# A change to a kernel

A Trainium2 kernel in raw Bass. Each change is traced through the code before it is run; then its result is given, and at the end why.

## The inputs

From the reference program:

~~~python
D_MODEL = 1024
BATCH = 1
SEQ = 512
DEPTH = 2
CHUNK = 64
RMS_EPS = 1e-6
SSM_GROUP = 16
SSM_WIDTH = D_MODEL // 4
SSM_GROUPS = SSM_WIDTH // SSM_GROUP
SSM_STATE = 64
GMLP_HEADS = 4
GMLP_HEAD_DIM = 64
GMLP_WIDTH = GMLP_HEADS * GMLP_HEAD_DIM
GMLP_BLOCK = 128
ATT_HEADS = 8
ATT_HEAD_DIM = 64
ATT_WIDTH = ATT_HEADS * ATT_HEAD_DIM
KV_RANK = 128
IDX_HEADS = 4
IDX_DIM = 64
TOPK_MAX = 256
Q_BLOCK = 128
MIX_WIDTH = SSM_WIDTH + GMLP_WIDTH + ATT_WIDTH
IN_SIZES = (SSM_WIDTH, GMLP_WIDTH, GMLP_WIDTH, ATT_WIDTH, KV_RANK, IDX_HEADS * IDX_DIM, IDX_DIM, IDX_HEADS)
IN_WIDTH = sum(IN_SIZES)
IN_SPLITS = [sum(IN_SIZES[:i + 1]) for i in range(len(IN_SIZES) - 1)]
PEER_HEADS = 8
PEER_KEY_DIM = 128
PEER_N_KEYS = 128
PEER_N_EXPERTS = PEER_N_KEYS * PEER_N_KEYS
PEER_TOPK = 16
PEER_TOKEN_BLOCK = 128
kernel_name = "hybrid_s5_gmlp_dsa_peer_adaln"
~~~

The reference program's inputs, by name, type and shape:

~~~text
x: float32 [1, 512, 1024]
c: float32 [1, 1024]
norm1_g: float32 [2, 1024]
norm2_g: float32 [2, 1024]
w_mod: float32 [2, 1024, 6144]
b_mod: float32 [2, 6144]
w_in: float32 [2, 1024, 1732]
ssm_a_re_log: float32 [2, 16, 64]
ssm_a_im: float32 [2, 16, 64]
ssm_b_re: float32 [2, 16, 64, 16]
ssm_b_im: float32 [2, 16, 64, 16]
ssm_c_re: float32 [2, 16, 16, 64]
ssm_c_im: float32 [2, 16, 16, 64]
ssm_d: float32 [2, 256]
ssm_log_dt: float32 [2, 16]
ssm_w_glu: float32 [2, 256, 256]
ssm_b_glu: float32 [2, 256]
gmlp_w_sp: float32 [2, 4, 128, 128]
gmlp_b_sp: float32 [2, 4, 128]
kv_norm_g: float32 [2, 128]
w_uk: float32 [2, 8, 64, 128]
w_uv: float32 [2, 8, 128, 64]
w_out: float32 [2, 1024, 1024]
peer_w_q: float32 [2, 1024, 1024]
peer_k1: float32 [2, 128, 64]
peer_k2: float32 [2, 128, 64]
peer_u: float32 [2, 16384, 1024]
peer_v: float32 [2, 16384, 1024]
final_g: float32 [1024]
~~~

## The kernel

This version passes the check below. Parts that the changes do not touch are left out, as marked.

~~~python
import math
from contextlib import ExitStack
import concourse.bass as bass
from concourse import mybir
F32 = mybir.dt.float32
I32 = mybir.dt.int32
U32 = mybir.dt.uint32
ALU = mybir.AluOpType
ACT = mybir.ActivationFunctionType
AXX = mybir.AxisListType.X
D = 1024
T = 128
SEQ = 512
NB = SEQ // T
DEPTH = 2
KT = D // 128
EPS = 1e-6
IN_W = 1732
AH, AHD, RANK = 8, 64, 128
IH = 4
TOPK = 128
PH, PK, NKEY = 8, 16, 128
HK = PH * PK
NEXP = NKEY * NKEY
NR = 8
GB = 4
NBAT = HK // GB
AHEAD = NR // GB
NEG = -1e30
GONE = -3e38
GELU_A, GELU_S = 0.044715, math.sqrt(2.0 / math.pi)
C_V, C_Q, C_CKV, C_QI, C_KI, C_WI = 512, 768, 1280, 1408, 1664, 1728
GROUPS = [(0, 512), (512, 512), (1024, 512), (1536, IN_W - 1536)]
SHIFT1, SCALE1, GATE1, SHIFT2, SCALE2, GATE2 = range(6)
PACE = {
    "start": [3], "projected": [4, 5, 6, 7], "states": [8], "gated": [9],
    "picked": [10 + (r + 1) * 6 // 16 for r in range(16)],
    "heads": [16 + (3 * h + 1) // 4 for h in range(8)],
    "values": [22], "x1": [23], "h2": [25], "queries": [25],
    "routing": [26, 27, 28, 28, 29, 30],
}
def upto(stage, i=0):
    return PACE[stage][i]
NAMES = """x_in ss1 h_ready hT_ps hT_sb proj_ps proj_sb ki_cached bu_ps bu_used prods y_ps glu_in glu_th
yg_ready z_ps z_th vn_ready ckvn_ready g_ps mix_ready ckvT_ps ckv_cached sc_ps relu_sb qa_ps qa_sb
lg_ps lg_used nmax exp_done p_ready pt_ps pt_sb o_ps o_sb yc_ps yc_sb out_ps x1_ready ss2 h2_ready
h2T_ps h2T_sb pq_ps pq_sb s_ps top_ready gexp routed chain act_pre act_th w_ready diag_ready dots
mixed xn_ready x_stored x1_loaded x1_saved cc_exp crep_ready e_ready e_ps mod_ps mod_added params c_loaded w_l0 w_l1
gain_in state_re debug""".split()
def build(nc, A, out, debug=None):
    ctx = ExitStack()
    with ctx:
        def sb(name, cols, dt=F32, rows=128):
            return ctx.enter_context(nc.sbuf_tensor(name, [rows, cols], dt))
        def ps(name, cols):
            return ctx.enter_context(nc.psum_tensor(name, [128, cols], F32))
        ringU = [sb(f"ringU{i}", D) for i in range(NR)]
        ringV = [sb(f"ringV{i}", D) for i in range(NR)]
        wring = [sb(f"wring{i}", KT * 512) for i in range(2)]
        modb = sb("modb", 6 * D)
        wk = sb("wk", 4 * D)
        xs, hh, hT = sb("xs", D), sb("hh", D), sb("hT", D)
        mixT = sb("mixT", D)
        pr = sb("pr", 3 * 512 + 260)
        h2g, g2g = sb("h2g", D), sb("g2g", D)
        cosT, sinT = sb("cosT", D), sb("sinT", D)
        BBre, BBim = sb("BBre", 256), sb("BBim", 256)
        CCre, nCre, nCim = sb("CCre", 256), sb("nCre", 256), sb("nCim", 256)
        wglu, wuk, wuv, wsT = sb("wglu", 512), sb("wuk", 512), sb("wuv", 512), sb("wsT", 512)
        kT, kvg, bsp = sb("kT", 128), sb("kvg", 128), sb("bsp", 512, rows=1)
        ckv_all, ckvT_all, kiT_all = sb("ckv_all", 512), sb("ckvT_all", 512), sb("kiT_all", 512)
        nd0 = sb("nd0", 512)
        ident = sb("ident", 128)
        diag = sb("diag", GB * 128)
        ones = sb("ones", 64, rows=1)
        gate_w, gate_g = sb("gate_w", HK), sb("gate_g", HK)
        idx_w, idx_g = sb("idx_w", HK, U32), sb("idx_g", HK, U32)
        val, vix = sb("val", 256), sb("vix", 256, U32)
        cv, cpos = sb("cv", HK), sb("cpos", HK, U32)
        m8 = sb("m8", 8)
        sm = pr[:, 0:40 * 8]
        iota16 = sb("iota16", 16)
        cols = sb("cols", 64)
        it = sb("it", 16, I32)
        state = sb("state", 16)
        abat, atmp = sb("abat", 2 * GB), sb("atmp", 2 * GB)
        wbat = sb("wbat", 2 * GB)
        py = ps("py", D)
        pj = [ps("pj0", 512), ps("pj1", 512)]
        pw = ps("pw", 4 * 512)
        x_mid = nc.dram_tensor("x_mid", [SEQ, D], F32, kind="Internal").ap()
        x_mix = nc.dram_tensor("x_mix", [SEQ, D], F32, kind="Internal").ap()
        ux = A["peer_u"].rearrange("l e d -> (l e) d")
        vx = A["peer_v"].rearrange("l e d -> (l e) d")
        def col(i, n=1):
            return cols[:, i:i + n]
        SS1, RS1, SS2, RS2, B128, LIMP, PCOL, HALF, ODD = range(9)
        V5, R5, MU, DEN, NM, RD, WSC, DSK, BGH, CACT, EVEN = 9, 14, 19, 23, 31, 39, 47, 51, 53, 55, 63
        S = {n: ctx.enter_context(nc.semaphore(n)) for n in NAMES}
        nums = sorted(s.num for s in S.values())
        assert nums == list(range(nums[0], nums[0] + len(nums)))
        arrive = ctx.enter_context(nc.semaphore("arrive"))
        go = {e: ctx.enter_context(nc.semaphore("go_" + e)) for e in ("pool", "act", "pe", "dve")}
        landU = [ctx.enter_context(nc.semaphore(f"landU{i}")) for i in range(NR)]
        landV = [ctx.enter_context(nc.semaphore(f"landV{i}")) for i in range(NR)]
        consts = ctx.enter_context(nc.semaphore("consts"))
        LAND = 16 * HK // NR
        NPAR = 35
        def meet(eng, name):
            eng.drain().then_inc(arrive, 1)
            eng.wait_ge(go[name], 1)
            eng.sem_inc(go[name], -1)
# ... lines 113 to 118 left out
            leg(0, 0, True, None, 0)
            with eng.Fori(1, NB) as b:
                leg(0, b, True, (0, b - 1), (b - 1) * LAND)
            leg(1, 0, True, (0, NB - 1), (NB - 1) * LAND)
            with eng.Fori(1, NB) as b:
                leg(1, b, True, (1, b - 1), (b + (NB - 1)) * LAND)
            leg(1, 0, False, (1, NB - 1), (2 * NB - 1) * LAND)
        block = ctx.enter_context(nc.Block())
        def is_first(b):
            return isinstance(b, int) and b == 0
        @block.gpsimd
        def _(pool):
            pool.memset(ident[:, :], 0.0).then_inc(consts, 1)
            pool.memset(ones[:, :], 1.0).then_inc(consts, 1)
            pool.memset(ckv_all[:, :], 0.0).then_inc(consts, 1)
            pool.memset(ckvT_all[:, :], 0.0).then_inc(consts, 1)
            pool.memset(kiT_all[:, :], 0.0).then_inc(consts, 1)
            pool.iota(wk[:, 0:512].bitcast(I32), pattern=[[1, 512]], base=0, channel_multiplier=-1).then_inc(consts, 1)
            pool.iota(it[:, 0:1], pattern=[[0, 1]], base=0, channel_multiplier=1).then_inc(consts, 1)
            pool.iota(wk[:, 512:528].bitcast(I32), pattern=[[1, 16]], base=0, channel_multiplier=0).then_inc(consts, 1)
            pool.wait_ge(consts, 8)
            pool.affine_select(out=ident[:, :], in_=ident[:, :], compare_op=ALU.not_equal, fill=1.0,
                               base=0, pattern=[[-1, 128]], channel_multiplier=1).then_inc(consts, 1)
            def leg(l, b, mixers, g, before):
                def rows(ring, land, src, j, freed, idx):
                    for k in range(j * GB, (j + 1) * GB):
                        if k >= NR and g is not None:
                            pool.wait_ge(freed, k - NR + 1)
                        pool.indirect_dma_start(
                            out=ring[k % NR][:, :], out_offset=None, in_=src,
                            in_offset=bass.IndirectOffsetOnAxis(ap=idx[:, k % HK:k % HK + 1], axis=0),
                        ).then_inc(land[k % NR], 16)
                if g is not None:
                    rows(ringU, landU, ux, AHEAD, S["dots"], idx_g)
                    for j in range(AHEAD, NBAT):
                        if j + 1 < NBAT:
                            rows(ringU, landU, ux, j + 1, S["dots"], idx_g)
                        rows(ringV, landV, vx, j, S["mixed"], idx_g)
                if mixers:
                    pool.wait_ge(S["routed"], 1)
                    for j in range(NBAT, NBAT + AHEAD):
                        rows(ringU, landU, ux, j, S["dots"], idx_w)
                    for j in range(NBAT, NBAT + AHEAD):
                        rows(ringV, landV, vx, j, S["mixed"], idx_w)
                meet(pool, "pool")
            legs(pool, leg)
        @block.scalar
        def _(a):
            def leg(l, b, mixers, g, before):
                done = [0]
                def gathered(n):
                    if g is None:
                        return
                    while done[0] < n:
                        j = done[0]
                        if j < NBAT:
                            a.wait_ge(S["act_pre"], j + 1)
                            a.activation(atmp[:, (j % 2) * GB:(j % 2 + 1) * GB], atmp[:, (j % 2) * GB:(j % 2 + 1) * GB],
                                         ACT.Tanh, scale=GELU_S).then_inc(S["act_th"], 1)
                        if j >= 1:
                            a.wait_ge(S["w_ready"], j)
                            for k in range((j - 1) * GB, j * GB):
                                if k >= GB:
                                    a.wait_ge(S["mixed"], k - GB + 1)
                                a.activation(diag[:, (k % GB) * 128:(k % GB + 1) * 128], ident[:, :], ACT.Copy,
                                             scale=wbat[:, k % (2 * GB):k % (2 * GB) + 1]).then_inc(S["diag_ready"], 1)
                        done[0] += 1
                def copy(dst, src, sem):
                    a.activation(dst, src, ACT.Copy).then_inc(S[sem], 1)
                if mixers:
                    if is_first(b):
                        a.wait_ge(S["c_loaded"], 16)
                        a.activation(cols[:, EVEN - 8:EVEN], sm[:, 312:320], ACT.Exp, scale=-1.0).then_inc(S["cc_exp"], 1)
                    a.wait_ge(S["x_in"], 16)
                    if is_first(b):
                        gathered(2)
                        a.wait_ge(S["mod_added"], 24)
                    a.activation(hh[:, :], xs[:, :], ACT.Square, accum_out=col(SS1)).then_inc(S["ss1"], 1)
                    gathered(upto("start"))
                    for n in range(2):
                        a.wait_ge(S["hT_ps"], n + 1)
                        copy(hT[:, n * 512:(n + 1) * 512], pj[n][:, :], "hT_sb")
                    for n in range(4):
                        a.wait_ge(S["proj_ps"], n + 1)
                        wide = 512 if n < 3 else 260
                        copy(pr[:, n * 512:n * 512 + wide], pj[n % 2][:, 0:wide], "proj_sb")
                        if n < 3:
                            gathered(upto("projected", n))
                    copy(kiT_all[:, bass.ds(b * T, T)], pj[1][:, 128:256], "ki_cached")
                    gathered(upto("states"))
                    a.wait_ge(S["ckvT_ps"], 1)
                    copy(ckvT_all[:, bass.ds(b * T, T)], pj[1][:, 256:384], "ckv_cached")
                    copy(ckv_all[:, bass.ds(b * T, T)], wk[:, 1664:1792], "ckv_cached")
                    a.wait_ge(S["glu_in"], 1)
                    a.activation(wk[:, 256:512], wk[:, 256:512], ACT.Tanh, scale=GELU_S).then_inc(S["glu_th"], 1)
                    gathered(upto("gated"))
                    a.wait_ge(S["z_ps"], 1)
                    for j in range(2):
                        a.activation(wk[:, 512 + j * 128:640 + j * 128], pj[0][:, 256 + j * 128:384 + j * 128], ACT.Tanh,
                                     scale=0.5, bias=col(BGH + j)).then_inc(S["z_th"], 1)
                    for h in range(IH):
                        a.wait_ge(S["sc_ps"], h + 1)
                        a.activation(wk[:, 2048 + h * 512:2560 + h * 512], pw[:, h * 512:(h + 1) * 512],
                                     ACT.Relu).then_inc(S["relu_sb"], 1)
                    for n in range(2):
                        a.wait_ge(S["qa_ps"], n + 1)
                        a.activation(hh[:, n * 512:(n + 1) * 512], pj[n][:, :], ACT.Copy,
                                     scale=AHD ** -0.5).then_inc(S["qa_sb"], 1)
                    gathered(upto("picked", 15))
                    def evac_p(h):
                        a.wait_ge(S["pt_ps"], h + 1)
                        if h >= 2:
                            a.wait_ge(S["o_ps"], h - 1)
                        copy(hT[:, (h % 2) * 512:(h % 2 + 1) * 512], pj[h % 2][:, :], "pt_sb")
                        if h in (3, 7):
                            a.wait_ge(S["o_ps"], h + 1)
                            if h == 3:
                                a.wait_ge(S["mix_ready"], 2)
                            copy(pr[:, (h // 4) * 512:(h // 4 + 1) * 512], pw[:, 1024:1536], "o_sb")
                    for h in range(AH):
# ... lines 239 to 243 left out
                        if h >= 1:
                            evac_p(h - 1)
                        gathered(upto("heads", h))
                    evac_p(AH - 1)
                    a.wait_ge(S["yc_ps"], 1)
                    copy(mixT[:, 512:1024], pw[:, 1536:2048], "yc_sb")
                    gathered(upto("values"))
                    a.wait_ge(S["x1_ready"], 2)
                    gathered(upto("x1"))
                    a.activation(wk[:, 1024:2048], xs[:, :], ACT.Square, accum_out=col(SS2)).then_inc(S["ss2"], 1)
                    gathered(upto("h2"))
                    for n in range(2):
                        a.wait_ge(S["h2T_ps"], n + 1)
                        copy(hT[:, n * 512:(n + 1) * 512], pj[n][:, :], "h2T_sb")
                    for n in range(2):
                        a.wait_ge(S["pq_ps"], n + 1)
                        copy(pr[:, n * 512:(n + 1) * 512], pj[n][:, :], "pq_sb")
                        if n == 0:
                            gathered(upto("queries"))
                    gathered(upto("routing", 4))
                    a.wait_ge(S["top_ready"], 1)
                    a.activation(gate_w[:, :], gate_w[:, :], ACT.Exp).then_inc(S["gexp"], 1)
                gathered(NBAT + 1)
                meet(a, "act")
            legs(a, leg)
        @block.tensor
        def _(t):
            t.wait_ge(consts, 9)
            def leg(l, b, mixers, g, before):
                done = [0]
                def gathered(n):
                    if g is None:
                        return
                    while done[0] < n:
                        j = done[0]
                        if j >= 1:
                            for k in range((j - 1) * GB, j * GB):
                                t.wait_ge(S["diag_ready"], k + 1)
                                t.wait_ge(landV[k % NR], before + 16 * (k // NR + 1))
                                for c in range(2):
                                    mm = t.matmul(py[:, c * 512:(c + 1) * 512], diag[:, (k % GB) * 128:(k % GB + 1) * 128],
                                                  ringV[k % NR][:, c * 512:(c + 1) * 512], start=k == 0, stop=k == HK - 1)
                                mm.then_inc(S["mixed"], 1)
                        done[0] += 1
                def turn(dst, src, last=None):
                    m = t.transpose(dst, src, ident[:, :])
                    if last:
                        m.then_inc(S[last], 1)
                wn = [0]
                def weights():
                    n = wn[0]
                    wn[0] += 1
                    t.wait_ge(S[f"w_l{n % 2}"], 16 * (n // 2 + 1))
                    return wring[n % 2]
                if mixers:
                    if is_first(b):
                        t.wait_ge(S["e_ready"], 1)
                        for i in range(2):
                            turn(pw[:, i * 128:(i + 1) * 128], wk[:, 512 + i * 128:640 + i * 128])
                            turn(pw[:, 256 + i * 128:384 + i * 128], wk[:, 768 + i * 128:896 + i * 128])
                            turn(pw[:, 512 + i * 128:640 + i * 128], wk[:, 1280 + i * 128:1408 + i * 128])
                            turn(pw[:, 768 + i * 128:896 + i * 128], wk[:, 1536 + i * 128:1664 + i * 128])
                        for h in range(4):
                            turn(pw[:, 1024 + h * 128:1152 + h * 128], wk[:, 2048 + h * 128:2176 + h * 128])
                        turn(pw[:, 1536:1664], wk[:, 1792:1920], "e_ps")
                        t.wait_ge(S["crep_ready"], 1)
                        for n in range(12):
                            wt = weights()
                            if n >= 2:
                                t.wait_ge(S["mod_added"], n - 1)
                            for k in range(KT):
                                mm = t.matmul(pj[n % 2][:, :], mixT[:, k * 128:(k + 1) * 128], wt[:, k * 512:(k + 1) * 512],
                                              start=k == 0, stop=k == KT - 1)
                            mm.then_inc(S["mod_ps"], 1)
                            gathered(n // 4)
                    gathered(2)
                    t.wait_ge(S["h_ready"], 1)
                    for k in range(KT):
                        turn(pj[k // 4][:, (k % 4) * 128:(k % 4 + 1) * 128], hh[:, k * 128:(k + 1) * 128],
                             "hT_ps" if k % 4 == 3 else None)
                    t.wait_ge(S["hT_sb"], 2)
                    def across(dst, wt, gc, c0, width, last=None):
                        for k in range(KT):
                            mm = t.matmul(dst, wt[:, k * gc + c0:k * gc + c0 + width], hT[:, k * 128:(k + 1) * 128],
                                          start=k == 0, stop=k == KT - 1)
                        return mm
                    def along(dst, wt, gc, c0, width):
                        for k in range(KT):
                            mm = t.matmul(dst, hT[:, k * 128:(k + 1) * 128], wt[:, k * gc + c0:k * gc + c0 + width],
                                          start=k == 0, stop=k == KT - 1)
                        return mm
                    wt = weights()
                    for f in range(4):
                        mm = across(pj[0][:, f * 128:(f + 1) * 128], wt, 512, f * 128, 128)
                    mm.then_inc(S["proj_ps"], 1)
                    gathered(upto("projected", 0) - 1)
                    wt = weights()
                    along(pj[1][:, 0:256], wt, 512, 0, 256)
                    for f in range(2):
                        mm = across(pj[1][:, 256 + f * 128:384 + f * 128], wt, 512, 256 + f * 128, 128)
                    mm.then_inc(S["proj_ps"], 1)
                    t.wait_ge(S["proj_sb"], 1)
                    for ri, BB in enumerate((BBre, BBim)):
                        for j in range(2):
                            for q in range(4):
                                mm = t.matmul(pw[:, q * 512 + ri * 256 + j * 128:q * 512 + ri * 256 + (j + 1) * 128],
                                              BB[32 * q:32 * q + 32, j * 128:(j + 1) * 128],
                                              pr[32 * q:32 * q + 32, j * 128:(j + 1) * 128], start=True, stop=True)
                    mm.then_inc(S["bu_ps"], 1)
                    gathered(upto("projected", 1) - 1)
                    wt = weights()
                    for f in range(2):
                        across(pj[0][:, f * 128:(f + 1) * 128], wt, 512, f * 128, 128)
                    along(pj[0][:, 256:384], wt, 512, 256, 128)
                    across(pj[0][:, 384:512], wt, 512, 384, 128).then_inc(S["proj_ps"], 1)
                    gathered(upto("projected", 2) - 1)
                    wt = weights()
                    gc = GROUPS[3][1]
# ... lines 362 to 365 left out
                    along(pj[1][:, 256:260], wt, gc, 192, 4).then_inc(S["proj_ps"], 1)
                    gathered(upto("projected", 3) - 1)
                    t.wait_ge(S["prods"], 1)
                    t.wait_ge(S["proj_sb"], 3)
# ... lines 370 to 376 left out
                    mm.then_inc(S["y_ps"], 1)
                    gathered(upto("states") - 1)
                    t.wait_ge(S["vn_ready"], 1)
                    t.wait_ge(S["ki_cached"], 1)
# ... lines 381 to 387 left out
                    turn(pj[1][:, 256:384], wk[:, 1664:1792], "ckvT_ps")
                    gathered(upto("gated") - 1)
                    t.wait_ge(S["yg_ready"], 1)
                    for jo in range(2):
# ... lines 392 to 404 left out
                    for n in range(2):
# ... lines 406 to 409 left out
                        mm.then_inc(S["qa_ps"], 1)
                    gathered(upto("picked", 15) - 1)
                    t.wait_ge(S["relu_sb"], 4)
                    t.wait_ge(S["qa_sb"], 2)
                    def logits(h):
                        if h >= 2:
                            t.wait_ge(S["lg_used"], h - 1)
                        q = hh[:, (h % 2) * 512 + (h // 2) * 128:(h % 2) * 512 + (h // 2 + 1) * 128]
                        t.matmul(pw[:, (h % 2) * 512:(h % 2 + 1) * 512], q, ckvT_all[:, :],
                                 start=True, stop=True).then_inc(S["lg_ps"], 1)
                    def values(h):
                        t.wait_ge(S["p_ready"], h + 1)
                        if h >= 2:
# ... lines 423 to 433 left out
                    for h in range(AH):
                        logits(h)
                        if h >= 1:
                            values(h - 1)
                        gathered(upto("heads", h) - 1)
                    values(AH - 1)
                    t.wait_ge(S["o_sb"], 2)
                    for h in range(AH):
                        mm = t.matmul(pw[64 * (h % 2):64 * (h % 2) + 64, 1536 + (h // 2) * 128:1664 + (h // 2) * 128],
                                      wuv[:, h * 64:(h + 1) * 64], pr[:, h * 128:(h + 1) * 128], start=True, stop=True)
                    mm.then_inc(S["yc_ps"], 1)
                    gathered(upto("values") - 1)
                    t.wait_ge(S["yc_sb"], 1)
                    for n in range(2):
# ... lines 448 to 451 left out
                        mm.then_inc(S["out_ps"], 1)
                    gathered(upto("h2") - 1)
                    t.wait_ge(S["h2_ready"], 1)
                    for k in range(KT):
# ... lines 456 to 458 left out
                    for n in range(2):
# ... lines 460 to 463 left out
                        if n == 0:
                            gathered(upto("queries") - 1)
                    t.wait_ge(S["pq_sb"], 2)
                    for half in range(2):
# ... lines 468 to 470 left out
                    mm.then_inc(S["s_ps"], 1)
                    gathered(upto("routing", 4) - 1)
                gathered(NBAT + 1)
                meet(t, "pe")
            legs(t, leg)
        @block.vector
        def _(v):
# ... lines 478 to 488 left out
            def leg(l, b, mixers, g, before):
                done, chained = [0], [0]
                def link(ins):
                    chained[0] += 1
                    ins.then_inc(S["chain"], 1)
                    v.wait_ge(S["chain"], chained[0])
                def note(ins):
                    chained[0] += 1
                    ins.then_inc(S["chain"], 1)
                def settled():
                    v.wait_ge(S["chain"], chained[0])
                def weigh(j):
                    v.wait_ge(S["act_th"], j + 1)
                    s = slice((j % 2) * GB, (j % 2 + 1) * GB)
                    link(v.scalar_tensor_tensor(wbat[:, s], atmp[:, s], 1.0, abat[:, s], ALU.add, ALU.mult))
                    v.tensor_tensor(wbat[:, s], wbat[:, s], gate_g[:, j * GB:(j + 1) * GB], ALU.mult).then_inc(S["w_ready"], 1)
                def gathered(n):
                    if g is None:
                        return
                    while done[0] < n:
                        j = done[0]
                        if j < NBAT:
                            s = slice((j % 2) * GB, (j % 2 + 1) * GB)
                            for k in range(j * GB, (j + 1) * GB):
                                v.wait_ge(landU[k % NR], before + 16 * (k // NR + 1))
                                c = k % (2 * GB)
                                v.tensor_tensor_reduce(out=ringU[k % NR][:, :], in0=ringU[k % NR][:, :], in1=h2g[:, :],
                                                       scale=1.0, scalar=0.0, op0=ALU.mult, op1=ALU.add,
                                                       accum_out=abat[:, c:c + 1]).then_inc(S["dots"], 1)
                            v.wait_ge(S["dots"], (j + 1) * GB)
                            link(v.tensor_tensor(atmp[:, s], abat[:, s], abat[:, s], ALU.mult))
                            link(v.tensor_scalar(atmp[:, s], atmp[:, s], GELU_A, 1.0, ALU.mult, ALU.add))
                            v.tensor_tensor(atmp[:, s], atmp[:, s], abat[:, s], ALU.mult).then_inc(S["act_pre"], 1)
                        if j >= 1:
                            if j >= 3:
                                v.wait_ge(S["diag_ready"], (j - 2) * GB)
                            weigh(j - 1)
                        done[0] += 1
                def rsqrt(dst, src, bits):
                    tmp = bits.bitcast(F32)
                    link(v.tensor_scalar(bits, src.bitcast(I32), 1, None, ALU.logical_shift_right))
                    link(v.tensor_scalar(dst.bitcast(I32), bits, -1.0, float(0x5f3759df), ALU.mult, ALU.add))
                    for _ in range(3):
                        link(v.tensor_tensor(tmp, dst, dst, ALU.mult))
                        link(v.tensor_tensor(tmp, tmp, src, ALU.mult))
                        link(v.tensor_scalar(tmp, tmp, -0.5, 1.5, ALU.mult, ALU.add))
                        link(v.tensor_tensor(dst, dst, tmp, ALU.mult))
                def sm8(i):
                    return sm[:, i * 8:(i + 1) * 8]
# ... lines 538 to 553 left out
                def parameters():
# ... lines 555 to 638 left out
                    def by8(x):
                        return x.unsqueeze(2).broadcast_to([128, 8, 16])
                    def v3(x):
                        return x.rearrange("p (m h) -> p m h", m=8)
# ... lines 643 to 646 left out
                    link(v.tensor_tensor(bbr, bbr, tb, ALU.subtract))
                    link(v.tensor_tensor(bbi, bi, by8(fre), ALU.mult))
                    link(v.tensor_tensor(tb, br, by8(fim), ALU.mult))
                    link(v.tensor_tensor(bbi, bbi, tb, ALU.add))
                    link(v.memset(wk[:, 512:1024], 0.0))
                    for src, at in ((bbr, 512), (bbi, 768)):
                        e5 = wk[:, at:at + 256].rearrange("p (j q g h) -> p j q g h", j=2, q=4, g=2)
                        s5 = src.rearrange("p (q j) h -> p j q h", j=2)
                        for gg in range(2):
                            lo = 64 * gg
                            note(v.tensor_copy(e5[lo:lo + 64, :, :, gg, :], s5[lo:lo + 64]))
                    for at, to in ((1024, 1280), (1152, 1536)):
                        for gg, msk in ((0, EVEN), (1, ODD)):
                            c4 = wk[:, to:to + 256].rearrange("p (j g n) -> p j g n", j=2, g=2)[:, :, gg, :]
                            s4 = wk[:, at:at + 128].rearrange("p (j n) -> p j n", j=2)
                            note(v.tensor_scalar(c4, s4, col(msk), None, ALU.mult))
                    settled()
                    v.tensor_copy(m8[:, :], mag).then_inc(S["e_ready"], 1)
                    v.wait_ge(S["e_ps"], 1)
                    note(v.tensor_copy(BBre[:, :], pw[:, 0:256]))
                    note(v.tensor_copy(BBim[:, :], pw[:, 256:512]))
                    note(v.tensor_copy(CCre[:, :], pw[:, 512:768]))
                    note(v.tensor_scalar(nCre[:, :], pw[:, 512:768], -1.0, None, ALU.mult))
                    note(v.tensor_scalar(nCim[:, :], pw[:, 768:1024], -1.0, None, ALU.mult))
                    note(v.tensor_copy(wsT[:, :], pw[:, 1024:1536]))
                    note(v.tensor_copy(kT[:, :], pw[:, 1536:1664]))
                    settled()
                    link(v.memset(wsT[64:128, :].rearrange("p (h t) -> p h t", h=4)[:, :, 0:64], 0.0))
                    link(v.tensor_scalar(cols[:, BGH:BGH + 2], cols[:, BGH:BGH + 2], 0.5, None, ALU.mult))
                    link(v.memset(state[:, :], 0.0))
                    link(v.memset(col(B128), 0.0))
                    link(v.tensor_scalar(col(LIMP), col(HALF), 64.0, 64.0, ALU.mult, ALU.add))
                    link(v.tensor_tensor(col(LIMP), col(LIMP), col(PCOL), ALU.subtract))
                    gathered(1)
                    for n in range(12):
                        v.wait_ge(S["mod_ps"], n + 1)
                        v.tensor_tensor(modb[:, n * 512:(n + 1) * 512], modb[:, n * 512:(n + 1) * 512], pj[n % 2][:, :],
                                        ALU.add).then_inc(S["mod_added"], 1)
                        gathered(n // 4)
                    v.wait_ge(S["mod_added"], 12)
                    for i, gain in ((SCALE1, hh), (SCALE2, hT)):
                        m = modb[:, i * D:(i + 1) * D]
                        v.scalar_tensor_tensor(m, m, 1.0, gain[:, :], ALU.add, ALU.mult).then_inc(S["mod_added"], 6)
                    v.wait_ge(S["mod_added"], 24)
                def mod(i, c0=0, n=D):
                    return modb[:, i * D + c0:i * D + c0 + n]
                def normed(ss, rs, scale, shift, ready):
                    link(v.tensor_scalar(col(ss), col(ss), 1.0 / D, EPS, ALU.mult, ALU.add))
                    rsqrt(col(rs), col(ss), it[:, 2:3])
                    link(v.scalar_tensor_tensor(hh[:, :], xs[:, :], col(rs), mod(scale), ALU.mult, ALU.mult))
                    v.tensor_tensor(hh[:, :], hh[:, :], mod(shift), ALU.add).then_inc(S[ready], 1)
                def mixer():
                    if is_first(b):
                        parameters()
                    else:
                        link(v.tensor_scalar(col(B128), col(B128), 128.0, None, ALU.add))
                        link(v.tensor_scalar(col(LIMP), col(LIMP), 128.0, None, ALU.add))
                    gathered(1)
                    v.wait_ge(S["ss1"], 1)
                    normed(SS1, RS1, SCALE1, SHIFT1, "h_ready")
                    gathered(upto("projected", 1))
                    v.wait_ge(S["bu_ps"], 1)
                    pq = pw[:, :].rearrange("p (q r x) -> p q r x", q=4, r=2)
                    bre, bim = pq[:, :, 0, :], pq[:, :, 1, :]
                    def q4(x):
                        return x.rearrange("p (q x) -> p q x", q=4)
                    t1, t2, t3, t4 = (wk[:, i * D:(i + 1) * D] for i in range(4))
                    cosq, sinq = q4(cosT[:, :]), q4(sinT[:, :])
                    note(v.tensor_tensor(q4(t1), bre, cosq, ALU.mult))
                    note(v.tensor_tensor(q4(t2), bim, sinq, ALU.mult))
                    note(v.tensor_tensor(q4(t3), bim, cosq, ALU.mult))
                    settled()
                    v.tensor_tensor(q4(t4), bre, sinq, ALU.mult).then_inc(S["bu_used"], 1)
                    note(v.tensor_tensor(t1, t1, t2, ALU.add))
                    v.wait_ge(S["bu_used"], 1)
                    link(v.tensor_tensor(t3, t3, t4, ALU.subtract))
                    gathered(upto("projected", 2))
                    for m in range(8):
                        ms = slice(m * 128, (m + 1) * 128)
                        mg = m8[:, m:m + 1].broadcast_to([128, 128])
                        note(v.tensor_tensor_scan(t2[:, ms], mg, t1[:, ms], state[:, m:m + 1], ALU.mult, ALU.add))
                        note(v.tensor_tensor_scan(t4[:, ms], mg, t3[:, ms], state[:, 8 + m:9 + m], ALU.mult, ALU.add))
                    settled()
                    gathered(upto("projected", 3))
                    note(v.tensor_tensor(t1, t2, cosT[:, :], ALU.mult))
                    note(v.tensor_tensor(t3, t4, sinT[:, :], ALU.mult))
                    settled()
                    note(v.tensor_tensor(t2, t2, sinT[:, :], ALU.mult))
                    link(v.tensor_tensor(t4, t4, cosT[:, :], ALU.mult))
                    def last(x):
                        return x.rearrange("p (m t) -> p m t", m=8)[:, :, T - 1]
# ... lines 738 to 742 left out
                    def h4(x):
                        return x.rearrange("p (h d) -> p h d", h=4)
                    def bc4(x):
                        return x.unsqueeze(2).broadcast_to([128, 4, 64])
# ... lines 747 to 758 left out
                    v.scalar_tensor_tensor(wk[:, 1664:1792], ckv, col(R5 + 4), kvg[:, :], ALU.mult, ALU.mult).then_inc(S["ckvn_ready"], 1)
                    gathered(upto("states"))
                    v.wait_ge(S["g_ps"], 1)
                    v.tensor_tensor(mixT[:, 256:512], pj[1][:, 0:256], pr[:, 256:512], ALU.mult).then_inc(S["mix_ready"], 1)
# ... lines 763 to 772 left out
                    v.tensor_scalar(y, y, 0.5, None, ALU.mult).then_inc(S["yg_ready"], 1)
                    gathered(upto("gated"))
                    v.wait_ge(S["z_th"], 2)
                    link(v.scalar_tensor_tensor(yt, wk[:, 512:768], 1.0, y, ALU.add, ALU.mult))
# ... lines 777 to 790 left out
                    link(v.tensor_tensor(nd, am, nd, ALU.add))
                    gathered(upto("gated") + 1)
                    for r in range(TOPK // 8):
                        link(v.max(val[:, 0:8], sc))
                        link(v.match_replace(sc, val[:, 0:8], sc, GONE))
                        gathered(upto("picked", r))
                    link(v.tensor_scalar(D_, sc, -2e38, NEG, ALU.is_gt, ALU.mult))
                    link(v.tensor_tensor(D_, D_, nd, ALU.add))
                    def scale_p(h):
                        v.wait_ge(S["exp_done"], h + 1)
                        link(v.reciprocal(col(RD + h), col(DEN + h)))
                        P = wk[:, 3072 + (h % 2) * 512:3584 + (h % 2) * 512]
                        v.tensor_scalar(P, P, col(RD + h), None, ALU.mult).then_inc(S["p_ready"], 1)
                    for h in range(AH):
# ... lines 805 to 807 left out
                        L = wk[:, 2048 + (h % 2) * 512:2560 + (h % 2) * 512]
# ... lines 809 to 812 left out
                        if h >= 1:
                            scale_p(h - 1)
                        gathered(upto("heads", h))
                    scale_p(AH - 1)
                    gathered(upto("values"))
                    for n in range(2):
                        v.wait_ge(S["out_ps"], n + 1)
# ... lines 820 to 822 left out
                    v.wait_ge(S["x1_ready"], 2)
                    gathered(upto("x1"))
                    v.wait_ge(S["ss2"], 1)
                    normed(SS2, RS2, SCALE2, SHIFT2, "h2_ready")
                    gathered(upto("h2"))
                    v.wait_ge(S["s_ps"], 1)
                    s16 = pw[:, :].rearrange("p (f n) -> p f n", f=16)
# ... lines 830 to 835 left out
                    for f in range(16):
                        note(v.max_index(i16[:, f, 0:8], v16[:, f, 0:8], s16[:, f, :]))
                        note(v.match_replace(r16[:, f, :], v16[:, f, 0:8], s16[:, f, :], GONE))
                        if f % 8 == 7:
                            gathered(upto("routing", f // 8))
                    settled()
                    for f in range(16):
# ... lines 843 to 846 left out
                    settled()
                    gathered(upto("routing", 2))
                    cand = wk[:, 0:2048].rearrange("p (h a b) -> p h a b", h=8, a=16)
                    va = val[:, 0:128].unsqueeze(2).broadcast_to([128, 128, 16]).rearrange("p (h a) b -> p h a b", h=8)
# ... lines 851 to 864 left out
                    settled()
                    gathered(upto("routing", 3))
                    for h in range(PH):
                        note(v.max(cv8[:, h, 8:16], d8[:, h, :]))
# ... lines 869 to 871 left out
                    settled()
                    gathered(upto("routing", 4))
                    gw8 = gate_w[:, :].rearrange("p (h k) -> p h k", h=8)
                    v.tensor_tensor(gw8, cv8, cv8[:, :, 0:1].broadcast_to([128, 8, 16]), ALU.subtract).then_inc(S["top_ready"], 1)
# ... lines 876 to 888 left out
                    for src, half, dst in ((af, 0, e1), (bf, 1, e2)):
# ... lines 890 to 893 left out
                        link(v.tensor_reduce(dst, eq, AXX, ALU.add))
                        gathered(upto("routing", 5))
                    link(v.tensor_scalar(e1, e1, float(NKEY), float(l * NEXP), ALU.mult, ALU.add))
                    link(v.tensor_tensor(e1, e1, e2, ALU.add))
# ... lines 898 to 904 left out
                if mixers:
                    mixer()
                gathered(NBAT + 1)
                if g is not None:
                    v.wait_ge(S["mixed"], HK)
                    v.wait_ge(S["x1_loaded"], 16)
                    link(v.tensor_tensor(wk[:, 0:D], py[:, :], g2g[:, :], ALU.mult))
                    if g[0] < DEPTH - 1:
                        v.tensor_tensor(wk[:, D:2 * D], wk[:, 0:D], wk[:, 3 * D:4 * D], ALU.add).then_inc(S["xn_ready"], 1)
# ... lines 914 to 923 left out
                if mixers:
                    note(v.tensor_copy(h2g[:, :], hh[:, :]))
                    note(v.tensor_copy(g2g[:, :], mod(GATE2)))
                    note(v.tensor_copy(gate_g[:, :], gate_w[:, :]))
                    note(v.tensor_copy(idx_g[:, :], idx_w[:, :]))
                meet(v, "dve")
            legs(v, leg)
        @block.sync
        def _(sp):
            sp.wait_ge(consts, 16)
            def bcast(row, n=128):
                return row.partition_broadcast(n)
            def leg(l, b, mixers, g, before):
# ... lines 937 to 939 left out
                def weights(src, c0, width):
                    n = wn[0]
                    wn[0] += 1
                    if n >= 2:
                        sem, count = users[n - 2]
                        sp.wait_ge(S[sem], count)
                    sp.dma_start(wring[n % 2][:, 0:KT * width].rearrange("p (k c) -> p k c", k=KT),
                                 src.rearrange("(k p) c -> p k c", p=128)[:, :, c0:c0 + width]).then_inc(S[f"w_l{n % 2}"], 16)
                def par(dst, src):
                    sp.dma_start(dst, src, allow_slow_non_contiguous=True).then_inc(S["params"], 16)
                    npar[0] += 1
# ... lines 951 to 1020 left out
                sp.sem_clear(range(nums[0], nums[-1] + 1))
                for s in go.values():
                    sp.sem_inc(s, 1)
            legs(sp, leg)
_INS = ["x", "c", "norm1_g", "norm2_g", "w_mod", "b_mod", "w_in", "ssm_a_re_log", "ssm_a_im", "ssm_b_re",
# ... lines 1026 to 1028 left out
DEBUG = None
def kernel(**inputs):
# ... lines 1031 to 1035 left out
    for name in _INS:
        a = np.ascontiguousarray(inputs[name])
        arrays[f"in_{name}"] = a
        A[name] = nc.dram_tensor(f"in_{name}", a.shape, mybir.dt.from_np(a.dtype), kind="ExternalInput").ap()
    out = nc.dram_tensor("out", (1, SEQ, D), F32, kind="ExternalOutput").ap()
# ... lines 1041 to 1044 left out
~~~

## The check

Each version is built for the chip and then run in the instruction-level simulator with its race detector on. The run must end, and the outputs must be finite and agree with the reference within bounds. A version can fail by a data race, a semaphore race, a deadlock, NaN or inf, wrong values, a read of memory that it has not written, or a refusal by the build. The simulator fills memory that was never written with NaN and refuses most reads of bytes that still belong to an earlier tile.

## Change 1, to the kernel above

~~~diff
--- before.py
+++ after.py
@@ -23,9 +23,11 @@
 HK = PH * PK
 NEXP = NKEY * NKEY
 NR = 8
-GB = 4
+GB = 2
 NBAT = HK // GB
 AHEAD = NR // GB
+LEAD = 2
+ND = 4
 NEG = -1e30
 GONE = -3e38
 GELU_A, GELU_S = 0.044715, math.sqrt(2.0 / math.pi)
@@ -33,11 +35,11 @@
 GROUPS = [(0, 512), (512, 512), (1024, 512), (1536, IN_W - 1536)]
 SHIFT1, SCALE1, GATE1, SHIFT2, SCALE2, GATE2 = range(6)
 PACE = {
-    "start": [3], "projected": [4, 5, 6, 7], "states": [8], "gated": [9],
-    "picked": [10 + (r + 1) * 6 // 16 for r in range(16)],
-    "heads": [16 + (3 * h + 1) // 4 for h in range(8)],
-    "values": [22], "x1": [23], "h2": [25], "queries": [25],
-    "routing": [26, 27, 28, 28, 29, 30],
+    "start": [6], "projected": [8, 10, 12, 14], "states": [16], "gated": [18],
+    "picked": [20 + (r + 1) * 3 // 4 for r in range(16)],
+    "heads": [32 + (h + 1) * 3 // 2 for h in range(8)],
+    "values": [45], "x1": [47], "h2": [50], "queries": [50],
+    "routing": [52, 54, 56, 57, 59, 61],
 }
 def upto(stage, i=0):
     return PACE[stage][i]
@@ -71,7 +73,7 @@
         ckv_all, ckvT_all, kiT_all = sb("ckv_all", 512), sb("ckvT_all", 512), sb("kiT_all", 512)
         nd0 = sb("nd0", 512)
         ident = sb("ident", 128)
-        diag = sb("diag", GB * 128)
+        diag = sb("diag", ND * 128)
         ones = sb("ones", 64, rows=1)
         gate_w, gate_g = sb("gate_w", HK), sb("gate_g", HK)
         idx_w, idx_g = sb("idx_w", HK, U32), sb("idx_g", HK, U32)
@@ -149,10 +151,11 @@
                             in_offset=bass.IndirectOffsetOnAxis(ap=idx[:, k % HK:k % HK + 1], axis=0),
                         ).then_inc(land[k % NR], 16)
                 if g is not None:
-                    rows(ringU, landU, ux, AHEAD, S["dots"], idx_g)
+                    for j in range(AHEAD, AHEAD + LEAD):
+                        rows(ringU, landU, ux, j, S["dots"], idx_g)
                     for j in range(AHEAD, NBAT):
-                        if j + 1 < NBAT:
-                            rows(ringU, landU, ux, j + 1, S["dots"], idx_g)
+                        if j + LEAD < NBAT:
+                            rows(ringU, landU, ux, j + LEAD, S["dots"], idx_g)
                         rows(ringV, landV, vx, j, S["mixed"], idx_g)
                 if mixers:
                     pool.wait_ge(S["routed"], 1)
@@ -178,9 +181,9 @@
                         if j >= 1:
                             a.wait_ge(S["w_ready"], j)
                             for k in range((j - 1) * GB, j * GB):
-                                if k >= GB:
-                                    a.wait_ge(S["mixed"], k - GB + 1)
-                                a.activation(diag[:, (k % GB) * 128:(k % GB + 1) * 128], ident[:, :], ACT.Copy,
+                                if k >= ND:
+                                    a.wait_ge(S["mixed"], k - ND + 1)
+                                a.activation(diag[:, (k % ND) * 128:(k % ND + 1) * 128], ident[:, :], ACT.Copy,
                                              scale=wbat[:, k % (2 * GB):k % (2 * GB) + 1]).then_inc(S["diag_ready"], 1)
                         done[0] += 1
                 def copy(dst, src, sem):
@@ -191,7 +194,7 @@
                         a.activation(cols[:, EVEN - 8:EVEN], sm[:, 312:320], ACT.Exp, scale=-1.0).then_inc(S["cc_exp"], 1)
                     a.wait_ge(S["x_in"], 16)
                     if is_first(b):
-                        gathered(2)
+                        gathered(5)
                         a.wait_ge(S["mod_added"], 24)
                     a.activation(hh[:, :], xs[:, :], ACT.Square, accum_out=col(SS1)).then_inc(S["ss1"], 1)
                     gathered(upto("start"))
@@ -281,7 +284,7 @@
                                 t.wait_ge(S["diag_ready"], k + 1)
                                 t.wait_ge(landV[k % NR], before + 16 * (k // NR + 1))
                                 for c in range(2):
-                                    mm = t.matmul(py[:, c * 512:(c + 1) * 512], diag[:, (k % GB) * 128:(k % GB + 1) * 128],
+                                    mm = t.matmul(py[:, c * 512:(c + 1) * 512], diag[:, (k % ND) * 128:(k % ND + 1) * 128],
                                                   ringV[k % NR][:, c * 512:(c + 1) * 512], start=k == 0, stop=k == HK - 1)
                                 mm.then_inc(S["mixed"], 1)
                         done[0] += 1
@@ -315,8 +318,8 @@
                                 mm = t.matmul(pj[n % 2][:, :], mixT[:, k * 128:(k + 1) * 128], wt[:, k * 512:(k + 1) * 512],
                                               start=k == 0, stop=k == KT - 1)
                             mm.then_inc(S["mod_ps"], 1)
-                            gathered(n // 4)
-                    gathered(2)
+                            gathered(n // 2)
+                    gathered(1)
                     t.wait_ge(S["h_ready"], 1)
                     for k in range(KT):
                         turn(pj[k // 4][:, (k % 4) * 128:(k % 4 + 1) * 128], hh[:, k * 128:(k + 1) * 128],
@@ -677,12 +680,12 @@
                     link(v.memset(col(B128), 0.0))
                     link(v.tensor_scalar(col(LIMP), col(HALF), 64.0, 64.0, ALU.mult, ALU.add))
                     link(v.tensor_tensor(col(LIMP), col(LIMP), col(PCOL), ALU.subtract))
-                    gathered(1)
+                    gathered(0)
                     for n in range(12):
                         v.wait_ge(S["mod_ps"], n + 1)
                         v.tensor_tensor(modb[:, n * 512:(n + 1) * 512], modb[:, n * 512:(n + 1) * 512], pj[n % 2][:, :],
                                         ALU.add).then_inc(S["mod_added"], 1)
-                        gathered(n // 4)
+                        gathered(n // 2)
                     v.wait_ge(S["mod_added"], 12)
                     for i, gain in ((SCALE1, hh), (SCALE2, hT)):
                         m = modb[:, i * D:(i + 1) * D]
@@ -701,7 +704,7 @@
                     else:
                         link(v.tensor_scalar(col(B128), col(B128), 128.0, None, ALU.add))
                         link(v.tensor_scalar(col(LIMP), col(LIMP), 128.0, None, ALU.add))
-                    gathered(1)
+                    gathered(2)
                     v.wait_ge(S["ss1"], 1)
                     normed(SS1, RS1, SCALE1, SHIFT1, "h_ready")
                     gathered(upto("projected", 1))
~~~

### Trace

1. The hunks in order.
   - Constants: `GB` 4 to 2, so `NBAT` 32 to 64 and `AHEAD` 2 to 4. New `LEAD = 2`, `ND = 4`. `abat`, `atmp`, `wbat` become 4 columns each.
   - `PACE`: every stage gets a new batch count.
   - `diag` is sized by `ND * 128`, 512 columns as before.
   - Pool: U rows are issued `LEAD` batches ahead of V rows; touches `ringU`, `ringV`, `landU`, `landV`, `dots`, `mixed`.
   - ACT: diag slot becomes `k % ND`, with wait `mixed >= k - ND + 1`.
   - ACT, first block: `gathered(2)` becomes `gathered(5)`.
   - PE: the matmul reads diag slot `k % ND`.
   - PE: `gathered(n // 4)` becomes `gathered(n // 2)` in the parameter loop, and the following `gathered(2)` becomes `gathered(1)`.
   - DVE in `parameters`: `gathered(1)` becomes `gathered(0)`, `gathered(n // 4)` becomes `gathered(n // 2)`.
   - DVE in `mixer`: `gathered(1)` becomes `gathered(2)`.

2. Small columns. Does any reuse of a 4-column buffer lose its order? The dot for row k writes `abat` column k % 4, and `weigh(j)` reads `(j % 2) * 2` onwards: batch 3 is k = 6, 7, columns 2, 3, so they match. Batch j overwrites what `weigh(j - 2)` read in trip j-1, and that read is inside `link`, which waits on `chain`. For `wbat`, trip j waits `diag_ready >= (j - 2) * GB`; at j = 3 that is 2, the two diags of batch 0, whose columns `weigh(2)` rewrites. At j = 63 it is 122, batches 0 to 60, and `weigh(62)` rewrites batch 60's columns. Those waits order every reuse.

3. Diag ring. ACT writes slot k % 4 after `a.wait_ge(S["mixed"], k - ND + 1)`; for k = 4 it waits for one completed matmul pair, k = 0, the last reader of slot 0. For k = 127 it waits for 124, which is row 123, slot 3. PE reads the same index `k % ND` after `diag_ready >= k + 1`. No race in the ring itself.

4. Pool. With g set, U batches 4, 5 (k = 8 to 11) wait `dots` 1 to 4. Then j = 4 issues U batch 6 (k = 12, 13; `dots` 5, 6) and V batch 4 (k = 8, 9; `mixed` 1, 2). At j = 61 it issues U batch 63; j = 62 and 63 issue V only, k up to 127. The prefetch covers batches 64 to 67, k = 128 to 135, one row for each of 8 slots, index `k % HK` = 0 to 7, waiting `dots`/`mixed` 121 to 128. Each slot lands 16 times a leg, 256 = `LAND`, so `before` still fits. Could the extra lead block the pool? U batch m follows V batch m-3, which needs `mixed` 2m-12, batches up to m-7. That is far behind what DVE needs, so the pool is not the tight link.

5. Pacing rule per engine, from the loops. ACT trip j does tanh j, then the diags of batch j-1, and for k >= 4 it needs rows up to 2j-5 mixed. So ACT trip 3 (k = 4, 5) needs `mixed` 1 then 2, trip 4 needs 3 and 4, trip 5 (k = 8, 9) needs 5 and 6. PE trip j mixes batch j-1; PE trip 0 does nothing, because `if j >= 1` fails. DVE trip j needs `act_th >= j`.

6. The first block of the second layer, `leg(1, 0, True, (0, NB - 1), ...)`. DVE does `gathered(n // 2)` after add n, PE after `mod_ps` n+1, so both reach `gathered(5)` at n = 10. At n = 4 PE needs `diag_ready` 2; ACT trip 1 gives it after `act_pre` 2 and `w_ready` 1, both from DVE's `gathered(2)` at n = 4, which from PE needs only `mod_ps` 5, already posted. ACT's `gathered(5)` needs `mixed` 4, which PE gives at n = 6. When ACT later reaches "start" = 6, PE has mixed batches 0 to 3, `mixed` = 8, above the 6 needed. This block's parameter phase closes on the printed lines, provided `x_in` comes early; its issue line on the sync queue is left out.

7. The other blocks, beginning with `leg(0, b, True, (0, b - 1), ...)` inside `eng.Fori(1, NB)`. Here `is_first(b)` is false, so ACT skips `gathered(5)` and PE skips the whole parameter loop. What has PE mixed when ACT needs it?
   - PE: `gathered(1)` runs only trip 0, so no matmul into `py` and no increment of `mixed`. Then `t.wait_ge(S["h_ready"], 1)`, eight transposes, and `t.wait_ge(S["hT_sb"], 2)`.
   - ACT: after `x_in` it runs Square with `ss1`, then `gathered(upto("start"))` = `gathered(6)`, trips 0 to 5, and only afterwards the two copies that increment `hT_sb`.
   - DVE: `gathered(2)` runs trips 0 and 1, then `ss1`, `normed` and `h_ready`, then `gathered(upto("projected", 1))` = `gathered(10)`.

8. Running it by hand. ACT trips 0 and 1 do tanh 0, 1 and diags 0, 1. DVE finishes `normed`, posts `h_ready`, and enters trips 2 and 3, giving `act_pre` 3, 4 and `w_ready` 2, 3. ACT trip 2 writes diags 2, 3 with no `mixed` wait, since k < 4. ACT trip 3 does tanh 3, passes `w_ready >= 3`, then at k = 4 executes `a.wait_ge(S["mixed"], 1)`. PE has transposed `hh`, posted `hT_ps` 2, and stands at `hT_sb >= 2`. ACT cannot issue the `hT_sb` copies, because they stand after `gathered(6)` in its program order, and ACT's queue is strict FIFO. PE's first mixing comes after `proj_ps` 1, at `gathered(upto("projected", 0) - 1)` = `gathered(7)`, beyond the `hT_sb` wait.

9. Can `mixed` be nonzero here from elsewhere? Its only printed increment is `mm.then_inc(S["mixed"], 1)` in PE's `gathered`. The preceding leg is `leg(0, 0, True, None, 0)`, where g is None and `gathered` returns at once. So even without the sync engine's `sem_clear` the value entering the first iteration is 0. The hidden body of `legs`/`leg` cannot add a mixing between the printed PE lines, which are contiguous from `gathered(1)` to the `hT_sb` wait.

10. Comparison of the counts the change replaced: with `GB = 4`, "start" was 3, so ACT's last trip was 2, needing `mixed` 1 to 4, and PE's `gathered(2)` had mixed batch 0 before `h_ready`. Those four rows met the need exactly. Now ACT's last trip before the copies needs `mixed` 6, batches 0 to 2, and PE supplies none. The two hunks disagree by three batches, so the cycle is ACT waits for PE's `mixed`, PE waits for ACT's `hT_sb`. DVE joins it: trip 5 needs `act_th` 5, which is tanh 4 of a trip ACT never reaches.

11. Other places. SBUF use falls slightly and every operand is of the same kind as before, so the build has nothing new to refuse. No unordered access turned up in steps 2 to 4. The first leg gathers nothing and should pass through; the prefetch there has no `dots` or `mixed` waits because g is None. The first fault met is then the cycle of step 8, in the first loop iteration with g set, on every schedule. The forecast is a hang.

Verdict before the run: it deadlocks (chance of passing: 3 in 100).

### Result

The version deadlocked.

~~~text
DeadlockException: Deadlock detected!
simulate(): machine quiescent with 8 timeline(s) still parked — deadlock:
  Core 0: PE waits for ACT, ACT waits for PE.
  The program has branches, so an instruction said to be still to come may never run.
  Core 0: PE is stuck at I-6999 (EventSemaphore, just before kernel.py:330): hT_sb (Sem104) is 0 and must be >= 2. ACT I-4324 (Activation, kernel.py:190) would add 1, but comes 10 instructions after I-4306, where ACT is stuck; 5 more instructions would add to it.
  Core 0: ACT is stuck at I-4306 (Activation, kernel.py:186): mixed (Sem156) is 0 and must be >= 1. PE I-7041 (Matmult, kernel.py:287) would add 1, but comes 35 instructions after I-6999, where PE is stuck; 511 more instructions would add to it.
  Core 0: PL is stuck at I-147 (RegisterMove, just before kernel.py:149): mixed (Sem156) is 0 and must be >= 1. PE I-7041 (Matmult, kernel.py:287) would add 1, but comes 35 instructions after I-6999, where PE is stuck; 511 more instructions would add to it.
  Core 0: SP is stuck at I-17631 (DMACopy, kernel.py:949): proj_ps (Sem105) is 0 and must be >= 1. PE I-7031 (Matmult, kernel.py:330) would add 1, but comes 32 instructions after I-6999, where PE is stuck; 11 more instructions would add to it.
  Core 0: DVE is stuck at I-11669 (EventSemaphore, just before kernel.py:506): diag_ready (Sem154) is 4 and must be >= 6. ACT I-4295 (Activation, kernel.py:186) adds 1 on each pass of its loop, and ACT is stuck in that loop at I-4306; 511 more instructions 
~~~

## Trying a fix

Step 8 found it: PE parked at `hT_sb` 0 of 2, ACT at `mixed` 0 of 1, its copies ten instructions away. DVE's `diag_ready` 4 of 6 follows; its line is cut. PE's `gathered(1)` set it off. It must mix three batches; `upto("start") - 1` mixes four, matching the later stages.

~~~diff
--- before.py
+++ after.py
@@ -320,5 +320,5 @@
                             mm.then_inc(S["mod_ps"], 1)
                             gathered(n // 2)
-                    gathered(1)
+                    gathered(upto("start") - 1)
                     t.wait_ge(S["h_ready"], 1)
                     for k in range(KT):
~~~

PE now mixes rows 0 to 7 before `h_ready`, so ACT's need of 6 is met. Diags 6 and 7 come from ACT trip 4, fed by DVE trips that follow the `h_ready` increment; V rows 0 to 7 are prefetched. Later stages keep PE one batch behind, enough for ACT. The open risk is layer two's first block: gathering at n = 4 may block if the left-out `x_in` load is issued after later weights. Chance of passing: 84 in 100.

The patched version passed the check.

The run confirms that four batches mixed before `h_ready` open the cycle; it was not run on a chip. The patch cures the fault and leaves the change's other counts alone. PE's `hh` transposes now stand behind four batches, where three suffice. The risk named for `x_in`, a guess at left-out lines, did not show. The printed later stages show nothing else to mend.

## Why change 1 failed

The rule is in the code: with g set, ACT's paced trips before the `hT` copies may wait only for rows that PE mixes before its own wait on those copies. A stage count of N on ACT needs `mixed` 2N - 6 for N of at least 4, so PE must have reached `gathered(N - 2)`. Before the change, PE's `gathered(2)` supplied the one batch that "start" of 3 asked for.

A chip would hang too: the waits are the program's own, and the Trainium skill's PSUM page states that ScalarE's queue is strict FIFO, with matmuls in program order.

The trace in hindsight. The forecast was right, by the true cause. Steps 7 and 8 decided it, and step 10's recount of the old counts holds. Step 10 leaves out one wait of DVE: trip 5 does need `act_th` 5, but it stops before that, at `diag_ready` >= (5 - 2) * 2 = 6, with 4 present. Step 9's argument that `mixed` starts at 0 is settled by the message. Step 6 left the issue of `x_in` open because the line is left out; the patched version keeps that first block's counts, where the new `gathered` does nothing more, and passes. No run showed a second fault.

To carry over. When a batch size, a ring depth or a per-stage pacing count changes, recompute at each stage which cross-engine count the last paced trip waits for. Check in every kind of block that the other engine posts it before it waits for anything that the paced engine issues only after those trips.
